# A change to a kernel

A Trainium2 kernel in raw Bass. Each change is traced through the code before it is run; then its result is given, and at the end why.

## The inputs

From the reference program:

~~~python
D_MODEL = 1024
BATCH = 1
SEQ = 256
DEPTH = 1
D_MIX = D_MODEL
D_POOL = D_MIX // 2
POOL_WINDOWS = (2, 4, 8, 16)
N_POOL_GROUPS = len(POOL_WINDOWS)
POOL_GROUP = D_POOL // N_POOL_GROUPS
D_ATTN = D_MIX - D_POOL
HEAD_DIM = 64
N_HEADS = D_ATTN // HEAD_DIM
DILATED_PATTERNS = ((128, 1), (512, 4), (2048, 16))
Q_BLOCK = 128
N_EXPERTS = 32
TOP_K = 4
D_EXPERT = D_MODEL
SWIGLU_LIMIT = 7.0
SWIGLU_ALPHA = 1.702
EPS = 1e-5
NEG_INF = -1e30
kernel_name = 'hybrid_pool_dilated_attn_moe'
_drawn_inputs = setup_inputs
def setup_inputs(seed: int = 0) -> dict:
    key = jax.random.key(seed)
    ks = jax.random.split(key, 14)
    f32 = jnp.float32
    d_in = D_POOL + 3 * D_ATTN
    nrm = lambda k, shape, scale: jax.random.normal(k, shape, f32) * scale
    return {
        'x': nrm(ks[0], (BATCH, SEQ, D_MODEL), 1.0),
        'g_mix': 1.0 + nrm(ks[1], (DEPTH, D_MODEL), 0.02),
        'w_in': nrm(ks[2], (DEPTH, D_MODEL, d_in), D_MODEL ** -0.5),
        'w_pool': nrm(ks[3], (DEPTH, N_POOL_GROUPS, POOL_GROUP, POOL_GROUP), POOL_GROUP ** -0.5),
        'pool_scale': 1.0 + nrm(ks[4], (DEPTH, D_POOL), 0.02),
        'w_out': nrm(ks[5], (DEPTH, D_MIX, D_MODEL), D_MIX ** -0.5),
        'g_ffn': 1.0 + nrm(ks[6], (DEPTH, D_MODEL), 0.02),
        'w_router': nrm(ks[7], (DEPTH, D_MODEL, N_EXPERTS), D_MODEL ** -0.5),
        'b_router': nrm(ks[8], (DEPTH, N_EXPERTS), 0.01),
        'w_gu': nrm(ks[9], (DEPTH, N_EXPERTS, D_MODEL, 2 * D_EXPERT), D_MODEL ** -0.5),
        'b_gu': nrm(ks[10], (DEPTH, N_EXPERTS, 2 * D_EXPERT), 0.01),
        'w_down': nrm(ks[11], (DEPTH, N_EXPERTS, D_EXPERT, D_MODEL), D_EXPERT ** -0.5),
        'b_down': nrm(ks[12], (DEPTH, N_EXPERTS, D_MODEL), 0.01),
        'g_final': 1.0 + nrm(ks[13], (D_MODEL,), 0.02),
    }
def setup_inputs(seed=0):
    import zlib
    import numpy as np
    out = dict(_drawn_inputs(seed))
    spreads = {}
    factors = {'b_gu': 8.0, 'b_down': 8.0, 'g_final': 2.745}
    for name, (base, spread) in spreads.items():
        noise = np.random.default_rng([zlib.crc32(name.encode()), seed]).standard_normal(out[name].shape)
        drawn = base * np.exp(spread * noise) if base else spread * noise
        out[name] = __import__('jax').numpy.asarray(drawn.astype(out[name].dtype))
    for name, factor in factors.items():
        out[name] = (out[name] * factor).astype(out[name].dtype)
    return out
~~~

## The kernel

This version passes the check below. Parts that the changes do not touch are left out, as marked.

~~~python
from contextlib import ExitStack
import concourse.bass as bass
import numpy as np
from concourse import mybir
F32 = mybir.dt.float32
F32R = mybir.dt.float32r
I32 = mybir.dt.int32
U32 = mybir.dt.uint32
ALU = mybir.AluOpType
ACT = mybir.ActivationFunctionType
AX = mybir.AxisListType
P = 128
T, D = 256, 1024
TT = T // P
DC = D // P
DP = 512
DA = 512
H, HD = 8, 64
WINDOWS = (2, 4, 8, 16)
PATTERNS = ((128, 1), (512, 4), (2048, 16))
E, K, FE = 32, 4, 1024
LIMIT, ALPHA, EPS = 7.0, 1.702, 1e-5
NEG = -1e30
SLOTS = 64
PAD = 16
# ... lines 26 to 39 stand in the diff
def constants():
    c = np.zeros((P, N_CONST), np.float32)
    def put(name, a):
        lo, hi = _AT[name]
        c[:a.shape[0], lo:hi] = a
    r = np.arange(P)
# ... lines 46 to 59 stand in the diff
                 w_gu, b_gu, w_down, b_down, g_final, consts, out):
    KB = 1024
    with ExitStack() as ctx:
        def sem(name):
            return ctx.enter_context(nc.semaphore(name))
# ... lines 65 to 67 left out
        def at(name, shape, dt, off):
            size = 4
            for s in shape[1:]:
                size *= s
            assert off + size <= arena_bytes, (name, off, size)
# ... lines 73 to 127 stand in the diff
            for s in shape[1:]:
                size *= s
            top[0] += (size + 31) // 32 * 32
            return at(name, shape, dt, top[0] - (size + 31) // 32 * 32)
# ... lines 132 to 142 stand in the diff
        scrap = small("scrap", [P, 1])
        top[0] = 197 * KB
        lg = small("lg", [P, TT, E])
        v8 = small("v8", [P, TT, 8])
        i8 = small("i8", [P, TT, 8], U32)
        i4 = small("i4", [P, TT, K])
        nv1 = small("nv1", [P, TT])
# ... lines 150 to 164 left out
        ps = ctx.enter_context(nc.psum_tensor("ps", [P, 8, 512], F32))
# ... lines 166 to 168 left out
        def c_(name, rows=P):
            lo, hi = _AT[name]
            return cst[0:rows, lo:hi]
        def bc(ap, *dims):
            return ap.broadcast_to(list(dims))
# ... lines 174 to 180 stand in the diff
        out_weighted, out_ready = sem("out_weighted"), [sem(f"out_ready{t}") for t in range(TT)]
        stored = sem("stored")
        squares, inv_ready, rstd_ready, scaled = sem("squares"), sem("inv_ready"), sem("rstd_ready"), sem("scaled")
# ... lines 184 to 202 stand in the diff
            sem("top_ready"), sem("exp4_done"), sem("mask_ready"), sem("ranked"), sem("comb_ready"),
            sem("comb_turned"))
        rounds_ready, ysc_zeroed, dispT_zeroed, comb2_zeroed = (
            sem("rounds_ready"), sem("ysc_zeroed"), sem("dispT_zeroed"), sem("comb2_zeroed"))
        unit_used = sem("unit_used")
        bias_turned, biasT_ready, bias_added = sem("bias_turned"), sem("biasT_ready"), sem("bias_added")
        gu_copied, outputs_ready = sem("gu_copied"), sem("outputs_ready")
        gu_turned, gate_clipped, up_clipped = sem("gu_turned"), sem("gate_clipped"), sem("up_clipped")
# ... lines 211 to 214 left out
        scattered, added, pair_taken = sem("scattered"), sem("added"), sem("pair_taken")
# ... lines 216 to 220 left out
        def buffer(half, k):
            return (half * ITER_U + PRE_U + k) % RAW
# ... lines 223 to 239 stand in the diff
                else:
                    u = first - GU_U
# ... lines 242 to 265 stand in the diff
            def iteration(j, half, last):
# ... lines 267 to 293 left out
        def _(pool):
            steps = [0]
            def link(ins):
                steps[0] += 1
                ins.then_inc(pool_step, 1)
                pool.wait_ge(pool_step, steps[0])
# ... lines 300 to 314 left out
            pool.tensor_tensor(mixT[:, 4:8, :], mixT[:, 4:8, :], uT[:, :, PAD:W], ALU.subtract).then_inc(pooled_ready, 1)
            pool.wait_ge(attended, 2)
            pool.memset(ysc[:, 0, :], 0.0).then_inc(ysc_zeroed, 1)
            pool.wait_ge(projected, 3)
            pool.memset(comb2[:], 0.0).then_inc(comb2_zeroed, 1)
            pool.memset(dispT[:, 1, :, :], 0.0).then_inc(dispT_zeroed, 1)
            pool.wait_ge(scaled, 2 * TT)
            pool.memset(ysc[:, 1, :], 0.0).then_inc(ysc_zeroed, 1)
            pool.wait_ge(rounds_ready, 1)
            last_pair = pool.snap(pool.value_load(further[0:1, 0:1], min_val=0, max_val=T // SLOTS - 1) * PAIRS + (PAIRS - 1))
            pool.wait_ge(gfin_loaded, 16)
            pool.wait_ge(added, last_pair * 4 + 6 + TT)
            pool.tensor_tensor(outs[:, 0, :], acc[:, 0, :], gfin[:], ALU.mult).then_inc(out_weighted, 1)
        @block.scalar
        def _(act):
# ... lines 330 to 386 stand in the diff
            def turned_scaled(t):
                act.wait_ge(h2_turned, 2 * t + 1)
                for c in range(4):
                    ins = act.activation(h2T[:, c, t * P:(t + 1) * P], ps[:, 4 + 2 * t, c * P:(c + 1) * P], ACT.Copy,
                                         scale=vecT[:, DC + 4 + c:DC + 5 + c])
                ins.then_inc(h2T_act, 1)
            def root(t):
                act.wait_ge(inv_ready, t + 2)
                act.activation(rs[:, t:t + 1], inv[:, t:t + 1], ACT.Sqrt).then_inc(rstd_ready, 1)
            sum_squares(0)
            turned_scaled(0)
            root(0)
            turned_scaled(1)
            sum_squares(1)
            root(1)
            act.activation(scrap[:], c_("ones")[:, 0:1], ACT.Exp)
            act.wait_ge(top_ready, 1)
# ... lines 404 to 409 stand in the diff
                               ps[:, M[job], :], ACT.Copy).then_inc(xT_ready, 1)
            def gu_copy(e, half, used):
# ... lines 412 to 414 left out
                act.activation(gu[:], ps[:, GU[half]:GU[half] + 2, :].rearrange("p a b -> p (a b)"),
                               ACT.Copy).then_inc(gu_copied, 1)
# ... lines 417 to 431 left out
            def iteration(i, last):
# ... lines 433 to 438 left out
                if not last:
                    gu_copy(i * 2 + 2, 0, used(i, 10))
                    sigmoid(i * 2 + 2)
                    y_copy(i, 1, used(i, 12))
                else:
                    act.activation(scrap[:], c_("ones")[:, 0:1], ACT.Sqrt)
                    act.wait_ge(unit_used, used(i, ITER_U - GU_U))
                    act.activation(ysc[0:SLOTS, 1, :], ps[0:SLOTS, Y[1], :], ACT.Copy).then_inc(outputs_ready, 1)
            with act.Fori(0, last_pair) as i:
                iteration(i, False)
            iteration(last_pair, True)
            for t in range(TT):
                act.wait_ge(added, last_pair * 4 + 6 + TT + 2 * t)
                act.activation(junk3[t][:], acc[:, t, :], ACT.Square, accum_out=ssq[:, t:t + 1]).then_inc(squares, 1)
            for t in range(TT):
                act.wait_ge(inv_ready, 4 + t)
                act.activation(rs[:, t:t + 1], inv[:, t:t + 1], ACT.Sqrt).then_inc(rstd_ready, 1)
            act.wait_ge(rstd_ready, 4)
            act.wait_ge(out_weighted, 1)
            act.activation(outs[:, 0, :], outs[:, 0, :], ACT.Copy, scale=rs[:, 0:1]).then_inc(out_ready[0], 1)
        @block.vector
        def _(dve):
            steps = [0]
            def link(ins):
# ... lines 463 to 518 stand in the diff
                                ps[:, 4 + n % 4, :]).then_inc(prT_dve, 1)
# ... lines 520 to 546 left out
            def normalise(t):
                dve.wait_ge(rstd_ready, t + 2)
                dve.scalar_tensor_tensor(out=h2[:, t, :], in0=acc[:, t, :], scalar=rs[:, t:t + 1], in1=gffn[:],
                                         op0=ALU.mult, op1=ALU.mult).then_inc(scaled, 1)
            def top(t):
                dve.wait_ge(logits, t + 1)
                link(dve.scalar_tensor_tensor(out=lg[:, t, :], in0=ps[:, t, 0:E], scalar=rs[:, t:t + 1],
                                              in1=brt[:], op0=ALU.mult, op1=ALU.add))
                link(dve.max(v8[:, t, :], lg[:, t, :]))
                link(dve.max_index(i8[:, t, :], v8[:, t, :], lg[:, t, :]))
            add_mixer(0, 0, 2, 1).then_inc(added, 1)
# ... lines 558 to 563 stand in the diff
            add_mixer(1, 1, 2, 3).then_inc(added, 1)
# ... lines 565 to 569 left out
            dve.tensor_scalar(nv1[:], v8[:, :, 0], -1.0, None, ALU.mult).then_inc(top_ready, 1)
# ... lines 571 to 616 left out
            link(dve.tensor_scalar(over[:], c_("limits"), most[:, 0:1], None, ALU.is_lt))
# ... lines 618 to 677 left out
            dve.wait_ge(rstd_ready, 5)
            dve.tensor_scalar(outs[:, 1, :], outs[:, 1, :], rs[:, 1:2], None, ALU.mult).then_inc(out_ready[1], 1)
        @block.tensor
        def _(pe):
            def mm(out_, lhsT, rhs, start=True, stop=True, shared=False):
                return pe.matmul(out_, lhsT, rhs, start=start, stop=stop, skip_group_check=shared)
# ... lines 684 to 741 stand in the diff
                    rows = slice((h % 2) * HD, (h % 2 + 1) * HD)
                    per = 512 // keys
# ... lines 744 to 778 stand in the diff
                    out_ = ps[:, bank + h // 4, (h % 4) * (HD + 1):(h % 4 + 1) * (HD + 1)]
                    for kb in range(tile + 1):
# ... lines 781 to 802 stand in the diff
            project(0, 1, range(4, DC)).then_inc(projected, 1)
            project(1, 0, range(4, DC)).then_inc(projected, 1)
# ... lines 805 to 828 left out
            for m in range(DC):
                for h in range(2):
                    col = 2 * m + h
                    src = bgu[:, h * FE:(h + 1) * FE].rearrange("e (u q r) -> e u r q", q=P, r=4)[:, m // 4, m % 4, :]
# ... lines 833 to 850 left out
            def gu_unit(half, c, s, value):
# ... lines 852 to 854 left out
                for b in range(2):
# ... lines 856 to 862 stand in the diff
                pe.wait_ge(raw_loaded[s], value)
                for r in range(4):
                    m = 4 * u + r
# ... lines 866 to 872 stand in the diff
                for m in range(DC):
                    ins = pe.transpose(ps[:, M[m // 4], (m % 4) * P:(m % 4 + 1) * P],
                                       gu[:].rearrange("p (u q r) -> p u r q", q=P, r=4)[:, m // 4, m % 4, :], c_("ident"))
                ins.then_inc(gu_turned, 1)
            def scatter(t):
                for h in range(2):
                    rows = slice(h * SLOTS, (h + 1) * SLOTS)
                    for a in range(2):
                        ins = mm(ps[:, M[h], :], dispT[rows, a, t, :], ysc[rows, a, :], start=a == 0, stop=a == 1)
                    ins.then_inc(scattered, 1)
            pe.wait_ge(disp_ready, 1)
            pe.wait_ge(scaled, 2 * TT)
            gather(0)
            gather(1)
            for c in range(DC):
                pe.wait_ge(xT_ready, c // 4 + 1)
# ... lines 889 to 973 left out
~~~

## The check

Each version is built for the chip and then run in the instruction-level simulator with its race detector on. The run must end, and the outputs must be finite and agree with the reference within bounds. A version can fail by a data race, a semaphore race, a deadlock, NaN or inf, wrong values, a read of memory that it has not written, or a refusal by the build. The simulator fills memory that was never written with NaN and refuses most reads of bytes that still belong to an earlier tile.

## Change 1, to the kernel above

~~~diff
--- before.py
+++ after.py
@@ -26,14 +26,16 @@
 N_IN = DP + 3 * DA
 UW = 2048
 RAW = 8
+PLACE = (4, 5, 2, 3, 6, 7, 0, 1)
+HALF = N_IN // 2
 GU_U, DN_U = 4, 2
 EARLY = RAW - GU_U
 ITER_U = 2 * (GU_U + DN_U)
 PRE_U = GU_U
 PAIRS = E // 2
 _AT, _n = {}, 0
-for _name, _w in (("ident", P), ("earlier", P), ("ones", P), ("stack", SLOTS), ("slots", SLOTS), ("experts", E),
-                  ("limits", 4), ("count0", P), ("count1", 2 * P), ("invcount", 4 * PAD)):
+for _name, _w in (("ident", P), ("earlier", P), ("ones", P), ("slots", SLOTS), ("experts", E),
+                  ("limits", 4), ("lncount0", P), ("lncount1", 2 * P), ("invcount", 4 * PAD)):
     _AT[_name] = (_n, _n + _w)
     _n += _w
 N_CONST = _n
@@ -46,14 +48,14 @@
     put("ident", np.eye(P))
     put("earlier", r[:, None] < r[None, :])
     put("ones", np.ones((P, P)))
-    put("stack", np.concatenate([np.eye(SLOTS)] * 2))
     put("slots", np.tile(np.arange(SLOTS), (P, 1)))
     put("experts", np.tile(np.arange(E), (P, 1)))
     put("limits", np.tile([SLOTS, 2 * SLOTS, 3 * SLOTS, T], (P, 1)))
     diff = np.arange(T)[:, None] - np.arange(T)[None, :]
     seen = sum(((diff >= 0) & (diff % d == 0) & (diff // d <= w // d)).astype(np.float32) for w, d in PATTERNS)
-    put("count0", seen[:P, :P])
-    put("count1", seen[P:])
+    lncount = np.where(seen > 0, np.log(np.maximum(seen, 1)), NEG)
+    put("lncount0", lncount[:P, :P])
+    put("lncount1", lncount[P:])
     put("invcount", np.tile(np.concatenate([1.0 / np.minimum(np.arange(PAD) + 1.0, w) for w in WINDOWS]), (P, 1)))
     return c
 def hybrid_layer(nc, x, g_mix, w_in, w_pool, pool_scale, w_out, g_ffn, w_router, b_router,
@@ -73,55 +75,51 @@
             return nc.alloc_sbuf_tensor_at(name, shape, dt, offset=base + off)
         W = PAD + T
         raw = at("raw", [P, RAW, 2, UW], F32, 0)
-        acc = at("acc", [P, TT, D], F32, 144 * KB)
-        h2 = at("h2", [P, TT, D], F32, 152 * KB)
-        xT = at("xT", [P, DC, 2, SLOTS], F32, 160 * KB)
-        gu = at("gu", [P, FE], F32, 164 * KB)
-        gate = at("gate", [P, DC, SLOTS], F32, 168 * KB)
-        lin = at("lin", [P, DC, SLOTS], F32, 170 * KB)
-        sig = at("sig", [P, DC, SLOTS], F32, 172 * KB)
-        actT = at("actT", [P, 2, DC, SLOTS], F32, 176 * KB)
-        biased = at("biased", [P, DC, 2, SLOTS], F32, 180 * KB)
-        ysc = at("ysc", [P, 2, 512], F32, 184 * KB)
-        disp = at("disp", [P, TT, 2, SLOTS], F32, 189 * KB)
-        gated = at("gated", [P, TT, 2, 2, SLOTS], F32, 190 * KB)
-        dispT = at("dispT", [P, 2, TT, P], F32, 192 * KB)
-        comb2 = at("comb2", [P, TT, P], F32, 194 * KB)
-        biasT = at("biasT", [P, 2 * DC, E], F32, 195 * KB)
+        acc = at("acc", [P, TT, D], F32, 160 * KB)
+        xT = at("xT", [P, DC, 2, SLOTS], F32, 136 * KB)
+        gu = at("gu", [P, FE], F32, 140 * KB)
+        gate = at("gate", [P, DC, SLOTS], F32, 144 * KB)
+        lin = at("lin", [P, DC, SLOTS], F32, 146 * KB)
+        sig = at("sig", [P, DC, SLOTS], F32, 148 * KB)
+        actT = at("actT", [P, 2, DC, SLOTS], F32, 150 * KB)
+        biased = at("biased", [P, DC, 2, SLOTS], F32, 154 * KB)
+        dispT = at("dispT", [P, 2, TT, P], F32, 158 * KB)
+        ysc = at("ysc", [P, 2, 512], F32, 176 * KB)
+        biasT = at("biasT", [P, 2 * DC, E], F32, 180 * KB)
+        comb2 = at("comb2", [P, TT, P], F32, 182 * KB)
+        h2 = at("h2", [P, TT, D], F32, 184 * KB)
+        disp = at("disp", [P, TT, 2, SLOTS], F32, 192 * KB + 256)
+        gated = at("gated", [P, TT, 2, 2, SLOTS], F32, 193 * KB + 256)
         gfin = at("gfin", [P, D], F32, 128 * KB)
-        outs = at("outs", [P, TT, D], F32, 132 * KB)
-        junk3 = [at(f"junk3{t}", [P, D], F32, (152 + 4 * t) * KB) for t in range(TT)]
-        win = at("win", [P, DC, N_IN], F32, 0)
-        wsp = [at(f"wsp{n}", [P, 2, UW], F32R, off * KB) for n, off in enumerate((64, 80))]
-        hTh = at("hTh", [P, DC, T], F32R, 96 * KB)
-        hTl = at("hTl", [P, DC, T], F32R, 104 * KB)
-        wout = at("wout", [P, DC, D], F32, 112 * KB)
-        qT = at("qT", [P, 4, T], F32, 64 * KB)
-        kT = at("kT", [P, 4, T], F32, 68 * KB)
-        xr = at("xr", [P, TT, D], F32, 152 * KB)
-        sm1 = at("sm1", [P, H, 2 * P], F32, 152 * KB)
-        junk2 = [at(f"junk2{t}", [P, D], F32, (152 + 4 * t) * KB) for t in range(TT)]
-        junk = [at(f"junk{t}", [P, D], F32, (160 + 4 * t) * KB) for t in range(TT)]
-        pr1 = at("pr1", [P, H, 2 * P], F32, 160 * KB)
-        h2T = at("h2T", [P, DC, T], F32, 160 * KB)
-        sm0 = at("sm0", [P, H, P], F32, 168 * KB)
-        yat = at("yat", [P, TT, DA], F32, 168 * KB)
-        onehot = at("onehot", [P, TT, K, E], F32, 168 * KB)
-        weighted = at("weighted", [P, TT, K, E], F32, 169 * KB)
-        wpool = at("wpool", [P, 4, P], F32, 172 * KB)
-        neg0 = at("neg0", [P, P], F32, 174 * KB)
-        neg1 = at("neg1", [P, 2 * P], F32, 174 * KB + 512)
-        vecs = at("vecs", [2 * DC + 4, P], F32, 175 * KB + 512)
-        pr0 = at("pr0", [P, H, P], F32, 172 * KB)
-        gffn = at("gffn", [P, D], F32, 172 * KB)
-        uT = at("uT", [P, 4, W], F32, 176 * KB)
-        wsA = at("wsA", [P, 4, W], F32, 176 * KB + 16 * W)
-        wsB = at("wsB", [P, 4, W], F32, 176 * KB + 32 * W)
-        assert 48 * W <= 13 * KB
-        prT = at("prT", [P, 3 * H, P], F32, 176 * KB)
-        bgu = at("bgu", [E, 2 * FE], F32, 176 * KB)
-        mixT = at("mixT", [P, DC, T], F32, 189 * KB)
+        outs = at("outs", [P, TT, D], F32, 168 * KB)
+        junk3 = [at(f"junk3{t}", [P, D], F32, (184 + 4 * t) * KB) for t in range(TT)]
+        win = at("win", [P, 2, DC, HALF], F32, 0)
+        winl = at("winl", [P, 2, DC, HALF], F32R, 0)
+        winh = at("winh", [P, 2, DC, HALF], F32R, 64 * KB)
+        wout = at("wout", [P, DC, D], F32, 128 * KB)
+        hTh = at("hTh", [P, DC, T], F32R, 168 * KB)
+        hTl = at("hTl", [P, DC, T], F32R, 176 * KB)
+        junk = [at(f"junk{t}", [P, D], F32, (128 + 4 * t) * KB) for t in range(TT)]
+        diag = at("diag", [P, TT, P], F32, 136 * KB)
+        vecs = at("vecs", [2 * DC + 4, P], F32, 137 * KB)
+        mixT = at("mixT", [P, DC, T], F32, 0)
+        wsA = at("wsA", [P, 4, W], F32, 8 * KB)
+        wsB = at("wsB", [P, 4, W], F32, 8 * KB + 16 * W)
+        sm1 = at("sm1", [P, H, 2 * P], F32, 16 * KB + 512)
+        yat = at("yat", [P, TT, DA], F32, 16 * KB + 512)
+        sm0 = at("sm0", [P, H, P], F32, 24 * KB + 512)
+        wpool = at("wpool", [P, 4, P], F32, 28 * KB + 512)
+        uT = at("uT", [P, 4, W], F32, 184 * KB)
+        qT = at("qT", [P, 4, T], F32, 188 * KB + 256)
+        kT = at("kT", [P, 4, T], F32, 192 * KB + 256)
+        gffn = at("gffn", [P, D], F32, 192 * KB + 256)
         vau = at("vau", [P, TT, H, HD + 1], F32, 197 * KB)
+        prT = at("prT", [P, 3 * H, P], F32, 168 * KB)
+        bgu = at("bgu", [E, 2 * FE], F32, 168 * KB)
+        junk2 = [at(f"junk2{t}", [P, D], F32, (184 + 4 * t) * KB) for t in range(TT)]
+        h2T = at("h2T", [P, DC, T], F32, 128 * KB)
+        onehot = at("onehot", [P, TT, K, E], F32, 154 * KB)
+        weighted = at("weighted", [P, TT, K, E], F32, 155 * KB)
         top = [0]
         def small(name, shape, dt=F32):
             size = 4
@@ -132,11 +130,13 @@
         top[0] = 197 * KB + 4 * TT * H * (HD + 1)
         cst = small("cst", [P, N_CONST])
         wrt = small("wrt", [P, DC, E])
+        rsb = small("rsb", [P, T])
         brt = small("brt", [P, E])
         vecT = small("vecT", [P, 2 * DC + 4])
         ssq = small("ssq", [P, TT])
         inv = small("inv", [P, TT])
         rs = small("rs", [P, TT])
+        rsq = small("rsq", [P, TT])
         mxs = small("mxs", [P, 2, H])
         nmx = small("nmx", [P, 2, H])
         rden = small("rden", [P, 2, H])
@@ -174,7 +174,8 @@
         x_loaded = [sem(f"x_loaded{t}") for t in range(TT)]
         raw_loaded = [sem(f"raw_loaded{s}") for s in range(RAW)]
         win_loaded = [sem(f"win_loaded{c}") for c in range(DC)]
-        const_loaded, vec_loaded, wout_loaded = sem("const_loaded"), sem("vec_loaded"), sem("wout_loaded")
+        ident_loaded, const_loaded, vec_loaded, wout_loaded = (
+            sem("ident_loaded"), sem("const_loaded"), sem("vec_loaded"), sem("wout_loaded"))
         wpool_loaded, router_loaded = sem("wpool_loaded"), sem("router_loaded")
         bgu_loaded, bdown_loaded = sem("bgu_loaded"), sem("bdown_loaded")
         gffn_loaded, gfin_loaded = sem("gffn_loaded"), sem("gfin_loaded")
@@ -184,19 +185,20 @@
         dve_step, pool_step = sem("dve_step"), sem("pool_step")
         vec_turned, vec_ready = sem("vec_turned"), sem("vec_ready")
         x_turned, hTh_ready, hTl_ready = sem("x_turned"), sem("hTh_ready"), sem("hTl_ready")
-        win_high, win_low, ymix_dve = sem("win_high"), sem("win_low"), sem("ymix_dve")
-        u_summed, qk_summed = sem("u_summed"), sem("qk_summed")
+        win_high, win_low, ymix_dve = (
+            [sem(f"win_high{h}") for h in range(2)], [sem(f"win_low{h}") for h in range(2)], sem("ymix_dve"))
+        diag_ready, rsb_turned, rsb_ready = sem("diag_ready"), sem("rsb_turned"), sem("rsb_ready")
+        q_summed, u_summed, k_summed = sem("q_summed"), sem("u_summed"), sem("k_summed")
         win_used, q_ready, k_ready, u_ready, v_ready = (
             sem("win_used"), sem("q_ready"), sem("k_ready"), sem("u_ready"), sem("v_ready"))
         windows_summed, means_ready = sem("windows_summed"), sem("means_ready")
         pads_ready, pooled_ready, ypool_done, ypool_ready = (
             sem("pads_ready"), sem("pooled_ready"), sem("ypool_done"), sem("ypool_ready"))
-        scores, masked, max_ready, exp_done, probs = (
-            sem("scores"), sem("masked"), sem("max_ready"), sem("exp_done"), sem("probs"))
+        scores, masked, max_ready, exp_done = sem("scores"), sem("masked"), sem("max_ready"), sem("exp_done")
         probs_turned, prT_act, prT_dve, attended, yat_ready, yat_turned, ymix_ready = (
             sem("probs_turned"), sem("prT_act"), sem("prT_dve"), sem("attended"), sem("yat_ready"),
             sem("yat_turned"), sem("ymix_ready"))
-        half_projected, half_added = sem("half_projected"), sem("half_added")
+        half_added = sem("half_added")
         projected, h2_turned, h2T_act, h2T_dve, logits = (
             sem("projected"), sem("h2_turned"), sem("h2T_act"), sem("h2T_dve"), sem("logits"))
         top_ready, exp4_done, mask_ready, ranked, comb_ready, comb_turned = (
@@ -223,17 +225,21 @@
         block = ctx.enter_context(nc.Block())
         @block.sync
         def _(sp):
+            sp.dma_start(cst[:, 0:P], consts[:, 0:P]).then_inc(ident_loaded, 16)
             for t in range(TT):
                 sp.dma_start(acc[:, t, :], x[0, t * P:(t + 1) * P, :]).then_inc(x_loaded[t], 16)
-            sp.dma_start(cst[:], consts).then_inc(const_loaded, 16)
             for c in range(DC):
-                sp.dma_start(win[:, c, :], w_in[0, c * P:(c + 1) * P, :]).then_inc(win_loaded[c], 16)
-            sp.dma_start(wpool[:], w_pool[0].rearrange("g c d -> c g d")).then_inc(wpool_loaded, 16)
-            sp.dma_start(wout[:], w_out[0].rearrange("(c p) n -> p c n", p=P)).then_inc(wout_loaded, 16)
+                sp.dma_start(win[:, :, c, :], w_in[0, c * P:(c + 1) * P, :].rearrange("p (h n) -> p h n", h=2)).then_inc(
+                    win_loaded[c], 16)
+                if c == 1:
+                    sp.dma_start(cst[:, P:N_CONST], consts[:, P:N_CONST]).then_inc(const_loaded, 16)
             sp.dma_start(wrt[:], w_router[0].rearrange("(c p) e -> p c e", p=P)).then_inc(router_loaded, 16)
             sp.dma_start(brt[:], b_router.broadcast_to([P, E])).then_inc(router_loaded, 16)
+            sp.wait_ge(rsb_turned, 1)
+            sp.wait_ge(squares, 2)
+            sp.dma_start(wout[:], w_out[0].rearrange("(c p) n -> p c n", p=P)).then_inc(wout_loaded, 16)
             def load(e, first, s):
-                dst = raw[:, s].rearrange("p r n -> p (r n)")
+                dst = raw[:, PLACE[s]].rearrange("p r n -> p (r n)")
                 if first < GU_U:
                     src = w_gu[0, bass.ds(e, 1), 2 * first * P:2 * (first + 1) * P, :].rearrange(
                         "a (p r) n -> p (a r n)", r=2)
@@ -242,24 +248,26 @@
                     src = w_down[0, bass.ds(e, 1), 4 * u * P:4 * (u + 1) * P, :].rearrange(
                         "a (p r) n -> p (a r n)", r=4)
                 sp.dma_start(dst, src).then_inc(raw_loaded[s], 16)
-            for c in range(PRE_U):
-                sp.wait_ge(win_low, 2 * c + 2)
-                load(0, c, c)
-            sp.wait_ge(win_used, DC)
+            sp.wait_ge(u_summed, 1)
+            load(0, 0, 0)
+            load(0, 1, 1)
+            sp.dma_start(wpool[:], w_pool[0].rearrange("g c d -> c g d")).then_inc(wpool_loaded, 16)
+            sp.wait_ge(win_used, 1)
+            load(0, 2, 2)
+            load(0, 3, 3)
+            load(1, 0, 4)
             load(1, 1, 5)
-            load(1, 2, 6)
             sp.wait_ge(scores, 2)
-            load(1, 0, 4)
-            sp.wait_ge(probs_turned, 6)
             sp.dma_start(gffn[:], g_ffn.broadcast_to([P, D])).then_inc(gffn_loaded, 16)
-            sp.wait_ge(half_projected, 1)
-            load(1, 3, 7)
             sp.wait_ge(attended, 2)
             sp.dma_start(bgu[:], b_gu[0]).then_inc(bgu_loaded, 16)
             sp.wait_ge(ysc_zeroed, 1)
             for h in range(2):
                 sp.dma_start(ysc[h * SLOTS:h * SLOTS + E, 0, :], b_down[0, :, h * 512:(h + 1) * 512]).then_inc(bdown_loaded, 16)
             sp.wait_ge(projected, 3)
+            load(1, 2, 6)
+            load(1, 3, 7)
+            sp.wait_ge(logits, 2)
             sp.dma_start(gfin[:], g_final.rearrange("(a n) -> a n", a=1).broadcast_to([P, D])).then_inc(gfin_loaded, 16)
             sp.wait_ge(rounds_ready, 1)
             last_two = sp.snap(sp.value_load(further[0:1, 0:1], min_val=0, max_val=T // SLOTS - 1) * (PAIRS // 2) + (PAIRS // 2 - 1))
@@ -330,57 +338,68 @@
             act.dma_start(vecs[0:DC, :], g_mix.rearrange("a (c p) -> (a c) p", p=P)).then_inc(vec_loaded, 16)
             act.dma_start(vecs[DC:DC + 4, :], pool_scale.rearrange("a (c p) -> (a c) p", p=P)).then_inc(vec_loaded, 16)
             act.dma_start(vecs[DC + 4:2 * DC + 4, :], g_ffn.rearrange("a (c p) -> (a c) p", p=P)).then_inc(vec_loaded, 16)
-            act.wait_ge(const_loaded, 16)
-            act.activation(scrap[:], c_("ones")[:, 0:1], ACT.Sqrt)
-            for t in range(TT):
-                act.wait_ge(x_loaded[t], 16)
-            for t in range(TT):
-                act.activation(junk[t][:], acc[:, t, :], ACT.Square, accum_out=ssq[:, t:t + 1]).then_inc(squares, 1)
-            act.wait_ge(inv_ready, 1)
-            act.activation(rs[:], inv[:], ACT.Sqrt).then_inc(rstd_ready, 1)
-            def win_part(c):
-                act.wait_ge(win_loaded[c], 16)
-                if c >= 2:
-                    act.wait_ge(win_used, c - 1)
-                act.activation(wsp[c % 2][:, 0, :], win[:, c, :], ACT.Copy).then_inc(win_high, 1)
-            win_part(0)
-            act.wait_ge(vec_ready, 1)
-            for b in range(4):
+            act.wait_ge(ident_loaded, 16)
+            act.activation(scrap[:], c_("ident")[:, 0:1], ACT.Sqrt)
+            def win_part(h, c):
+                if h == 0:
+                    act.wait_ge(win_loaded[c], 16)
+                act.activation(winh[:, h, c, :], win[:, h, c, :], ACT.Copy).then_inc(win_high[h], 1)
+            def turned_high(b):
                 act.wait_ge(x_turned, b + 1)
                 for c in (2 * b, 2 * b + 1):
                     ins = act.activation(hTh[:, c, :], ps[:, b, (c % 2) * T:(c % 2 + 1) * T], ACT.Copy,
                                          scale=vecT[:, c:c + 1])
                 ins.then_inc(hTh_ready, 1)
-            for c in range(1, DC):
-                win_part(c)
-            act.wait_ge(u_summed, 1)
-            act.activation(uT[:, :, PAD:W], ps[:, 4:6, :].rearrange("p a (b t) -> p (a b) t", b=2),
-                           ACT.Copy).then_inc(u_ready, 1)
-            act.wait_ge(qk_summed, 1)
-            act.activation(qT[:].rearrange("p c t -> p (c t)"), ps[:, 0:2, :].rearrange("p a b -> p (a b)"),
+            act.wait_ge(vec_ready, 1)
+            turned_high(0)
+            win_part(0, 0)
+            turned_high(1)
+            turned_high(2)
+            turned_high(3)
+            win_part(0, 1)
+            for t in range(TT):
+                act.wait_ge(x_loaded[t], 16)
+                act.activation(junk[t][:], acc[:, t, :], ACT.Square, accum_out=ssq[:, t:t + 1]).then_inc(squares, 1)
+            win_part(1, 0)
+            win_part(0, 2)
+            act.wait_ge(inv_ready, 1)
+            act.activation(rs[:], inv[:], ACT.Sqrt).then_inc(rstd_ready, 1)
+            win_part(1, 1)
+            for c in range(3, DC):
+                win_part(0, c)
+                win_part(1, c - 1)
+            win_part(1, DC - 1)
+            act.activation(scrap[:], c_("ident")[:, 0:1], ACT.Exp)
+            act.wait_ge(q_summed, 1)
+            act.activation(qT[:].rearrange("p c t -> p (c t)"), ps[:, 6:8, :].rearrange("p a b -> p (a b)"),
                            ACT.Copy).then_inc(q_ready, 1)
-            def exps(tile, pr, sm):
+            def exps(tile, sm):
                 act.wait_ge(max_ready, tile + 1)
                 for s in range(H):
-                    ins = act.activation(pr[:, s, :], sm[:, s, :], ACT.Exp, bias=nmx[:, tile, s:s + 1])
+                    ins = act.activation(sm[:, s, :], sm[:, s, :], ACT.Exp, bias=nmx[:, tile, s:s + 1])
                 ins.then_inc(exp_done, 1)
             act.wait_ge(windows_summed, 1)
             for g, w in enumerate(WINDOWS):
                 ins = act.activation(mixT[:, 4 + g, PAD:T], (wsA, wsB)[g % 2][:, g, 2 * PAD:W], ACT.Copy, scale=1.0 / w)
             ins.then_inc(means_ready, 1)
-            exps(0, pr1, sm1)
-            act.wait_ge(ypool_done, 1)
-            for g in range(4):
-                ins = act.activation(mixT[:, g, :], ps[:, 6 + g // 2, (g % 2) * T:(g % 2 + 1) * T], ACT.Copy,
-                                     scale=vecT[:, DC + g:DC + g + 1])
-            ins.then_inc(ypool_ready, 1)
-            exps(1, pr0, sm0)
+            exps(0, sm1)
+            exps(1, sm0)
+            act.wait_ge(win_used, 1)
+            act.activation(vau[:, 1, :, 0:HD], ps[:, 3, :].rearrange("p (h d) -> p h d", h=H), ACT.Copy,
+                           scale=rs[:, 1:2]).then_inc(v_ready, 1)
             for n in (0, 2, 4):
                 act.wait_ge(probs_turned, n + 1)
                 act.activation(prT[:, 4 * n:4 * n + 4, :].rearrange("p a b -> p (a b)"), ps[:, 4 + n % 4, :],
                                ACT.Copy).then_inc(prT_act, 1)
+                if n == 2:
+                    act.wait_ge(ypool_done, 1)
+                    for g in range(4):
+                        ins = act.activation(mixT[:, g, :], ps[:, g // 2, (g % 2) * T:(g % 2 + 1) * T], ACT.Copy,
+                                             scale=vecT[:, DC + g:DC + g + 1])
+                    ins.then_inc(ypool_ready, 1)
             act.wait_ge(yat_turned, 1)
             act.activation(mixT[:, 4:6, :].rearrange("p a b -> p (a b)"), ps[:, 6, :], ACT.Copy).then_inc(ymix_ready, 1)
+            act.activation(scrap[:], c_("ident")[:, 0:1], ACT.Sqrt)
             def sum_squares(t):
                 act.wait_ge(added, 1 + t)
                 act.activation(junk2[t][:], acc[:, t, :], ACT.Square, accum_out=ssq[:, t:t + 1]).then_inc(squares, 1)
@@ -404,6 +423,7 @@
             for t in range(TT):
                 act.activation(e4[:, t, :], v8[:, t, 0:K], ACT.Exp, bias=nv1[:, t:t + 1],
                                accum_out=s4[:, t:t + 1]).then_inc(exp4_done, 1)
+            act.activation(scrap[:], c_("ident")[:, 0:1], ACT.Sigmoid)
             def gather_copy(job, count):
                 act.wait_ge(gathered, count)
                 act.activation(xT[:, 4 * job:4 * job + 4].rearrange("p c e s -> p (c e s)"),
@@ -463,56 +483,67 @@
                 steps[0] += 1
                 ins.then_inc(dve_step, 1)
                 dve.wait_ge(dve_step, steps[0])
-            dve.wait_ge(const_loaded, 16)
-            dve.tensor_scalar(neg0[:], c_("count0"), 0.0, NEG, ALU.is_equal, ALU.mult)
-            link(dve.tensor_scalar(neg1[:], c_("count1"), 0.0, NEG, ALU.is_equal, ALU.mult))
-            dve.wait_ge(squares, 2)
-            link(dve.tensor_scalar(inv[:], ssq[:], 1.0 / D, EPS, ALU.mult, ALU.add))
-            dve.reciprocal(inv[:], inv[:]).then_inc(inv_ready, 1)
-            dve.wait_ge(rstd_ready, 1)
-            for t in range(TT):
-                dve.tensor_scalar(xr[:, t, :], acc[:, t, :], rs[:, t:t + 1], None, ALU.mult).then_inc(scaled, 1)
             dve.wait_ge(vec_turned, 1)
             dve.tensor_copy(vecT[:], ps[:, 7, 0:2 * DC + 4]).then_inc(vec_ready, 1)
             dve.wait_ge(vec_ready, 1)
-            def win_rest(c):
-                dve.wait_ge(win_high, c + 1)
-                dve.tensor_tensor(wsp[c % 2][:, 1, :], win[:, c, :], wsp[c % 2][:, 0, :].bitcast(F32),
-                                  ALU.subtract).then_inc(win_low, 1)
-            win_rest(0)
-            for b in range(4):
+            def win_rest(h, c):
+                dve.wait_ge(win_high[h], c + 1)
+                dve.tensor_tensor(winl[:, h, c, :], win[:, h, c, :], winh[:, h, c, :].bitcast(F32),
+                                  ALU.subtract).then_inc(win_low[h], 1)
+            def turned_low(b):
                 dve.wait_ge(hTh_ready, b + 1)
                 for c in (2 * b, 2 * b + 1):
                     ins = dve.scalar_tensor_tensor(
                         out=hTl[:, c, :], in0=ps[:, b, (c % 2) * T:(c % 2 + 1) * T], scalar=vecT[:, c:c + 1],
                         in1=hTh[:, c, :].bitcast(F32), op0=ALU.mult, op1=ALU.subtract)
                 ins.then_inc(hTl_ready, 1)
-            for c in range(1, DC):
-                win_rest(c)
-            dve.wait_ge(qk_summed, 1)
-            dve.tensor_copy(kT[:].rearrange("p c t -> p (c t)"),
-                            ps[:, 2:4, :].rearrange("p a b -> p (a b)")).then_inc(k_ready, 1)
-            dve.wait_ge(win_used, DC)
+            turned_low(0)
+            win_rest(0, 0)
+            turned_low(1)
+            turned_low(2)
+            turned_low(3)
+            win_rest(0, 1)
+            dve.wait_ge(squares, 2)
+            link(dve.tensor_scalar(inv[:], ssq[:], 1.0 / D, EPS, ALU.mult, ALU.add))
+            dve.reciprocal(inv[:], inv[:]).then_inc(inv_ready, 1)
+            win_rest(1, 0)
+            win_rest(0, 2)
+            dve.wait_ge(rstd_ready, 1)
+            dve.tensor_scalar(rsq[:], rs[:], HD ** -0.5, None, ALU.mult)
             for t in range(TT):
-                ins = dve.tensor_copy(vau[:, t, :, 0:HD], ps[:, 6 + t, :].rearrange("p (h d) -> p h d", h=H))
-            ins.then_inc(v_ready, 1)
-            def mask_and_max(n, sm, bank, neg, keys):
+                ins = dve.tensor_scalar(diag[:, t, :], c_("ident"), rs[:, t:t + 1], None, ALU.mult)
+            ins.then_inc(diag_ready, 1)
+            win_rest(1, 1)
+            for c in range(3, DC):
+                win_rest(0, c)
+                if c == 3:
+                    dve.wait_ge(rsb_turned, 1)
+                    dve.tensor_copy(rsb[:], ps[:, 2, 0:T]).then_inc(rsb_ready, 1)
+                win_rest(1, c - 1)
+            win_rest(1, DC - 1)
+            def by_rstd(out_, bank):
+                return dve.tensor_tensor(out_, ps[:, bank:bank + 2, :].rearrange("p a (b t) -> p (a b) t", b=2),
+                                         bc(rsb[:].rearrange("p (a t) -> p a t", a=1), P, 4, T), ALU.mult)
+            dve.wait_ge(rsb_ready, 1)
+            dve.wait_ge(u_summed, 1)
+            by_rstd(uT[:, :, PAD:W], 4).then_inc(u_ready, 1)
+            dve.wait_ge(k_summed, 1)
+            by_rstd(kT[:], 0).then_inc(k_ready, 1)
+            def mask_and_max(n, sm, bank, lncount, keys):
                 dve.wait_ge(scores, n + 1)
                 dve.scalar_tensor_tensor(
                     out=sm[:], in0=ps[:, bank:bank + H * keys // 512, :].rearrange("p a (b k) -> p (a b) k", k=keys),
-                    scalar=HD ** -0.5, in1=bc(neg[:].rearrange("p (a k) -> p a k", a=1), P, H, keys),
+                    scalar=rsq[:, 1 - n:2 - n], in1=bc(c_(lncount).rearrange("p (a k) -> p a k", a=1), P, H, keys),
                     op0=ALU.mult, op1=ALU.add).then_inc(masked, 1)
                 dve.wait_ge(masked, n + 1)
                 link(dve.tensor_reduce(mxs[:, n, :], sm[:], AX.X, ALU.max))
                 dve.tensor_scalar(nmx[:, n, :], mxs[:, n, :], -1.0, None, ALU.mult).then_inc(max_ready, 1)
-            def times_count(n, pr, count, keys):
-                dve.wait_ge(exp_done, n + 1)
-                dve.tensor_tensor(pr[:], pr[:], bc(c_(count).rearrange("p (a k) -> p a k", a=1), P, H, keys),
-                                  ALU.mult).then_inc(probs, 1)
-            mask_and_max(0, sm1, 0, neg1, 2 * P)
-            mask_and_max(1, sm0, 4, neg0, P)
-            times_count(0, pr1, "count1", 2 * P)
-            times_count(1, pr0, "count0", P)
+            dve.wait_ge(const_loaded, 16)
+            mask_and_max(0, sm1, 4, "lncount1", 2 * P)
+            mask_and_max(1, sm0, 0, "lncount0", P)
+            dve.wait_ge(win_used, 1)
+            dve.tensor_scalar(vau[:, 0, :, 0:HD], ps[:, 2, :].rearrange("p (h d) -> p h d", h=H), rs[:, 0:1], None,
+                              ALU.mult).then_inc(v_ready, 1)
             for n in (1, 3, 5):
                 dve.wait_ge(probs_turned, n + 1)
                 dve.tensor_copy(prT[:, 4 * n:4 * n + 4, :].rearrange("p a b -> p (a b)"),
@@ -558,6 +589,7 @@
             add_mixer(1, 0, 1, 2).then_inc(half_added, 1)
             dve.wait_ge(gffn_loaded, 16)
             dve.wait_ge(router_loaded, 32)
+            dve.wait_ge(const_loaded, 16)
             turned_scaled(0)
             inverse_tile(0, 2)
             normalise(0)
@@ -684,58 +716,55 @@
             def stay_awake(n, bank=3):
                 for _ in range(n):
                     mm(ps[:, bank, :], c_("ident"), cst[:, 0:512])
-            pe.wait_ge(const_loaded, 16)
-            stay_awake(2)
+            pe.wait_ge(ident_loaded, 16)
+            for _ in range(8):
+                mm(ps[:, 4, 0:P], c_("ident"), c_("ident"))
             pe.wait_ge(vec_loaded, 48)
             pe.transpose(ps[:, 7, 0:2 * DC + 4], vecs[:], c_("ident", 2 * DC + 4)[:, 0:2 * DC + 4]).then_inc(vec_turned, 1)
-            def turn(src, done):
-                for c in range(DC):
-                    for t in range(TT):
-                        ins = pe.transpose(ps[:, c // 2, (c % 2) * T + t * P:(c % 2) * T + (t + 1) * P],
-                                           src[:, t, c * P:(c + 1) * P], c_("ident"))
-                    if c % 2:
-                        ins.then_inc(done, 1)
-            pe.wait_ge(scaled, 2)
-            turn(xr, x_turned)
-            def by_channel(c, bank, column):
-                wh, wl = wsp[c % 2][:, 0, :], wsp[c % 2][:, 1, :]
+            for t in range(TT):
+                pe.wait_ge(x_loaded[t], 16)
+            for c in range(DC):
+                for t in range(TT):
+                    ins = pe.transpose(ps[:, c // 2, (c % 2) * T + t * P:(c % 2) * T + (t + 1) * P],
+                                       acc[:, t, c * P:(c + 1) * P], c_("ident"))
+                if c % 2:
+                    ins.then_inc(x_turned, 1)
+            def by_channel(c, bank, h, column):
                 first, last = c == 0, c == DC - 1
                 for j in range(4):
                     o = ps[:, bank + j // 2, (j % 2) * T:(j % 2 + 1) * T]
                     cols = slice(column + j * P, column + (j + 1) * P)
-                    mm(o, wh[:, cols], hTh[:, c, :], start=first and j % 2 == 0, stop=False, shared=True)
-                    mm(o, wh[:, cols], hTl[:, c, :], start=False, stop=False, shared=True)
-                    ins = mm(o, wl[:, cols], hTh[:, c, :], start=False, stop=last, shared=True)
+                    mm(o, winh[:, h, c, cols], hTh[:, c, :], start=first and j % 2 == 0, stop=False, shared=True)
+                    mm(o, winh[:, h, c, cols], hTl[:, c, :], start=False, stop=False, shared=True)
+                    ins = mm(o, winl[:, h, c, cols], hTh[:, c, :], start=False, stop=last, shared=True)
                 return ins
-            def by_token(c):
-                wh, wl = wsp[c % 2][:, 0, :], wsp[c % 2][:, 1, :]
+            def by_token(c, h, column):
                 first, last = c == 0, c == DC - 1
                 for t in range(TT):
-                    o, cols, tok = ps[:, 6 + t, :], slice(DP + 2 * DA, N_IN), slice(t * P, (t + 1) * P)
-                    mm(o, hTh[:, c, tok], wh[:, cols], start=first, stop=False)
-                    mm(o, hTh[:, c, tok], wl[:, cols], start=False, stop=False)
-                    ins = mm(o, hTl[:, c, tok], wh[:, cols], start=False, stop=last)
+                    o, cols, tok = ps[:, 2 + t, :], slice(column, column + DA), slice(t * P, (t + 1) * P)
+                    mm(o, hTh[:, c, tok], winh[:, h, c, cols], start=first, stop=False)
+                    mm(o, hTh[:, c, tok], winl[:, h, c, cols], start=False, stop=False)
+                    ins = mm(o, hTl[:, c, tok], winh[:, h, c, cols], start=False, stop=last)
                 return ins
+            pe.wait_ge(vec_ready, 1)
             for c in range(DC):
-                if c < 2:
-                    pe.wait_ge(hTl_ready, 1)
-                pe.wait_ge(win_low, c + 1)
-                u = by_channel(c, 4, 0)
-                if c == 0:
-                    pe.wait_ge(vec_ready, 1)
-                    by_token(c)
-                    pe.wait_ge(hTl_ready, 4)
-                by_channel(c, 0, DP)
-                qk = by_channel(c, 2, DP + DA)
-                if c == DC - 1:
-                    u.then_inc(u_summed, 1)
-                    qk.then_inc(qk_summed, 1)
-                (by_token(c) if c else qk).then_inc(win_used, 1)
-            pe.wait_ge(q_ready, 1)
-            pe.wait_ge(k_ready, 1)
-            for n, (bank, keys) in enumerate(((0, 2 * P), (4, P))):
-                if n == 1:
-                    pe.wait_ge(u_ready, 1)
+                pe.wait_ge(hTl_ready, c // 2 + 1)
+                pe.wait_ge(win_low[0], c + 1)
+                q = by_channel(c, 6, 0, DP)
+                u = by_channel(c, 4, 0, 0)
+                if c == 4:
+                    pe.wait_ge(const_loaded, 16)
+                    pe.wait_ge(diag_ready, 1)
+                    for t in range(TT):
+                        ins = mm(ps[:, 2, t * P:(t + 1) * P], c_("ones"), diag[:, t, :])
+                    ins.then_inc(rsb_turned, 1)
+            q.then_inc(q_summed, 1)
+            u.then_inc(u_summed, 1)
+            for c in range(DC):
+                pe.wait_ge(win_low[1], c + 1)
+                k = by_channel(c, 0, 1, 0)
+            k.then_inc(k_summed, 1)
+            def score(n, bank, keys):
                 tile = 1 - n
                 for h in range(H):
                     s = (h % 2) * 4 + h // 2
@@ -744,35 +773,40 @@
                     ins = mm(ps[:, bank + s // per, (s % per) * keys:(s % per + 1) * keys],
                              qT[rows, h // 2, tile * P:(tile + 1) * P], kT[rows, h // 2, 0:keys])
                 ins.then_inc(scores, 1)
-            pe.wait_ge(pooled_ready, 1)
-            pe.wait_ge(wpool_loaded, 16)
-            pe.wait_ge(v_ready, 1)
-            for g in range(4):
-                ins = mm(ps[:, 6 + g // 2, (g % 2) * T:(g % 2 + 1) * T], wpool[:, g, :], mixT[:, 4 + g, :])
-            ins.then_inc(ypool_done, 1)
+            pe.wait_ge(rsb_ready, 1)
+            for c in range(DC):
+                if c == 2:
+                    pe.wait_ge(q_ready, 1)
+                    pe.wait_ge(u_ready, 1)
+                    pe.wait_ge(k_ready, 1)
+                    score(0, 4, 2 * P)
+                    score(1, 0, P)
+                v = by_token(c, 1, DA)
+            v.then_inc(win_used, 1)
             def project(t, n, chunks):
                 for c in chunks:
                     ins = mm(ps[:, 2 * t + n, :], mixT[:, c, t * P:(t + 1) * P],
                              wout[:, c, n * 512:(n + 1) * 512], start=c == 0, stop=c == DC - 1)
                 return ins
-            pe.wait_ge(ypool_ready, 1)
-            pe.wait_ge(wout_loaded, 16)
-            pe.wait_ge(masked, 1)
-            project(0, 0, range(4))
-            project(0, 1, range(4))
-            pe.wait_ge(probs, 1)
-            pe.wait_ge(masked, 2)
-            for n in range(6):
-                if n == 4:
-                    project(1, 0, range(2))
-                    pe.wait_ge(probs, 2)
-                    pe.wait_ge(prT_act, 1)
-                if n == 5:
-                    pe.wait_ge(prT_dve, 1)
+            def turn_probs(n):
                 for j in range(4):
-                    src = pr0[:, 4 * (n - 4) + j, :] if n >= 4 else pr1[:, 2 * n + j // 2, (j % 2) * P:(j % 2 + 1) * P]
+                    src = sm0[:, 4 * (n - 4) + j, :] if n >= 4 else sm1[:, 2 * n + j // 2, (j % 2) * P:(j % 2 + 1) * P]
                     ins = pe.transpose(ps[:, 4 + n % 4, j * P:(j + 1) * P], src, c_("ident"))
                 ins.then_inc(probs_turned, 1)
+            pe.wait_ge(exp_done, 1)
+            for n in range(4):
+                turn_probs(n)
+            pe.wait_ge(pooled_ready, 1)
+            pe.wait_ge(wpool_loaded, 16)
+            pe.wait_ge(masked, 2)
+            for g in range(4):
+                ins = mm(ps[:, g // 2, (g % 2) * T:(g % 2 + 1) * T], wpool[:, g, :], mixT[:, 4 + g, :])
+            ins.then_inc(ypool_done, 1)
+            pe.wait_ge(exp_done, 2)
+            pe.wait_ge(prT_act, 1)
+            turn_probs(4)
+            pe.wait_ge(prT_dve, 1)
+            turn_probs(5)
             def attend(tile, bank):
                 for h in range(H):
                     s = (h % 2) * 4 + h // 2
@@ -781,22 +815,26 @@
                         src = 2 * s + kb if tile else 2 * H + s
                         ins = mm(out_, prT[:, src, :], vau[:, kb, h, :], start=kb == 0, stop=kb == tile)
                 ins.then_inc(attended, 1)
-            project(1, 0, range(2, 4))
             pe.wait_ge(prT_act, 2)
             pe.wait_ge(prT_dve, 2)
             pe.wait_ge(pads_ready, 2)
+            pe.wait_ge(v_ready, 2)
             attend(1, 6)
             pe.wait_ge(prT_act, 3)
             pe.wait_ge(prT_dve, 3)
             attend(0, 4)
-            project(1, 1, range(2))
+            pe.wait_ge(ypool_ready, 1)
+            pe.wait_ge(wout_loaded, 16)
+            project(0, 0, range(4))
+            project(0, 1, range(4))
             pe.wait_ge(yat_ready, 2)
             for j in range(4):
                 for t in range(TT):
                     ins = pe.transpose(ps[:, 6 + j // 2, (j % 2) * T + t * P:(j % 2) * T + (t + 1) * P],
                                        yat[:, t, j * P:(j + 1) * P], c_("ident"))
             ins.then_inc(yat_turned, 1)
-            project(1, 1, range(2, 4)).then_inc(half_projected, 1)
+            project(1, 0, range(4))
+            project(1, 1, range(4))
             pe.wait_ge(ymix_ready, 1)
             pe.wait_ge(ymix_dve, 1)
             project(0, 0, range(4, DC))
@@ -856,7 +894,7 @@
                     for h in range(2):
                         col = h * FE + b * 512
                         ins = mm(ps[h * SLOTS:(h + 1) * SLOTS, GU[half] + b, :], xT[:, c, half, :],
-                                 raw[:, s, r, col:col + 512], start=c == 0, stop=c == DC - 1)
+                                 raw[:, PLACE[s], r, col:col + 512], start=c == 0, stop=c == DC - 1)
                 if r == 1:
                     ins.then_inc(unit_used, 1)
             def down_unit(half, u, s, value):
@@ -866,7 +904,7 @@
                     for h in range(2):
                         col = r % 2 * D + h * 512
                         ins = mm(ps[h * SLOTS:(h + 1) * SLOTS, Y[half], :], actT[:, half, m, :],
-                                 raw[:, s, r // 2, col:col + 512], start=m == 0, stop=m == DC - 1)
+                                 raw[:, PLACE[s], r // 2, col:col + 512], start=m == 0, stop=m == DC - 1)
                 ins.then_inc(unit_used, 1)
             def turn_gu(e):
                 pe.wait_ge(gu_copied, e + 1)
~~~

### Trace

1. Hunks in order.
   - Constants: `PLACE` and `HALF` added; `stack` dropped; `count0/1` become `lncount0/1`.
   - Arena: most buffers move. `win/winl` take 0–64 KB, `winh` 64–128 KB, `wout` 128–160 KB. `xr`, `wsp`, `pr0/1`, `neg0/1` go; `diag`, `rsb`, `rsq` arrive.
   - Semaphores: `ident_loaded`, `diag_ready`, `rsb_turned`, `rsb_ready`, `q_summed`, `k_summed` are new; `win_high/low` are per half; `probs`, `half_projected`, `qk_summed` go.
   - SP: new load order; raw slots pass through `PLACE`.
   - ACT: win copies by half, q copy, exps in place, v copy of tile 1, table preloads.
   - DVE: the `xr` scaling loop goes; `rsb`, `by_rstd` and log-count masks arrive.
   - PE: x is transposed unscaled; banks are q 6–7, u 4–5, k 0–1, v 2–3, rsb in 2.
   - `gu_unit` and `down_unit` index `raw` by `PLACE[s]`.

2. Raw slots against the weights. One slot is 2·2048·4 = 16 KB. `load(0,0,0)` and `load(0,1,1)` go to places 4 and 5, 64–96 KB, which is `winh` half 0. The preceding `sp.wait_ge(u_summed, 1)` rides on the last half-0 matmul, and the Trainium skill says matmuls complete in program order. DVE's read of `winh` is behind `win_low[0]`, which PE awaited. Slots 2–5 go to places 2, 3, 6, 7 (32–64 and 96–128 KB), after `win_used`, placed on the last v matmul. Slots 6 and 7 go to 0–32 KB after `projected` 3, past the `mixT` reads. These loads are ordered.

3. In-place split. ACT copies `win` to `winh` and increments `win_high[h]`; DVE waits `win_high[h] >= c+1`, then writes `winl` onto the same `win` bytes. For h=1 ACT has no load wait, but `win_part(1,c)` always follows `win_part(0,c)`, which waits `win_loaded[c]`: the first call is (1,0) after (0,0), a middle one (1,4) after (0,5), the last (1,7) after (0,7). Covered.

4. 128–160 KB. `junk`, `diag` (136 KB) and `vecs` (137 KB) lie under `wout`. SP waits `rsb_turned` 1 and `squares` 2. The PE reads of `vecs` and `diag` precede `rsb_turned`; both junk writes precede `squares` 2. Nothing older survives the load.

5. Does rsb hit a live bank? At c=4 PE holds `hTl_ready` ≥ 3, so DVE has finished b=2, which is bank 2; ACT's read of it is earlier through `hTh_ready`. Later v enters bank 2 behind `pe.wait_ge(rsb_ready, 1)`. k enters banks 0–1 after `hTl_ready` 4. The vec transpose in bank 7 is drained before q by `pe.wait_ge(vec_ready, 1)`.

6. Scores between v chunks. At c=2, v groups are open in banks 2 and 3. `score(0, 4, 2 * P)` fills banks 4–7 after `q_ready` and `u_ready`; `score(1, 0, P)` fills 0–1 after `k_ready`. A `start` clears only its own bank and quadrants, so the v sums survive.

7. Later PSUM reuse. Probability turns enter 4–7 behind `exp_done` 1, hence after `masked` 1. ypool enters 0–1 after `masked` 2. Turns 4 and 5 await `prT_act` 1 and `prT_dve` 1. Attention enters 6–7 and 4–5 after counts 2 and 3. `project(0, ...)` waits `ypool_ready`; `project(1, ...)` uses banks 2–3 after `v_ready` 2. The order is explicit.

8. Arithmetic. `ones.T @ diag` gives rstd of token t in every row. u and k are multiplied by it along the free dimension, v by `rs` per token partition, and q through `rsq[:, 1-n:2-n]` with tile 1−n. Adding log counts before exp equals multiplying by counts. Columns: half 0 is u at 0 and q at 512; half 1 is k at 0 and v at 512.

9. Constants. ACT waits `ident_loaded`; DVE's ident read follows `vec_turned`, which PE issued after `ident_loaded`. PE waits `const_loaded` before `ones`; DVE before `lncount`. Whether an unprinted line names `stack`, or clears the pads of `wsA` (now at 8 KB, under `win`) early, cannot be seen.

10. Space. Small tiles from 197 KB: 201728 + 4160 (`vau`) + 3744 (`cst`) + 1024 (`wrt`) + 1024 (`rsb`) + 128 + 96 + four of 32 + three of 64 + 32 = 212256 bytes. 208 KB is 212992. The declared arena size is not printed; no refusal is established.

11. Waits and increments lost with removed blocks. The deleted DVE loop reads `dve.tensor_scalar(xr[:, t, :], acc[:, t, :], rs[:, t:t + 1], None, ALU.mult).then_inc(scaled, 1)`, for two values of t. Its direct consumer `pe.wait_ge(scaled, 2)` is deleted too. Has `scaled` other consumers?

12. It has two, both printed and outside every hunk: Pool's `pool.wait_ge(scaled, 2 * TT)` before the second `ysc` memset, and PE's `pe.wait_ge(scaled, 2 * TT)` before `gather(0)`. With TT = 2 each needs 4. The remaining printed producer is `normalise(t)`, one increment per token tile. Previously `scaled` went 0→2 from `xr` and 2→4 from `normalise(0)` and `normalise(1)`, making 4 mean that h2 is complete. Now it goes 0→1→2 and stops.

13. Could an unseen line supply two more? The old threshold fits exactly 2 + 2; an extra increment would have let the old wait pass before h2 was whole. Nor does the diff add `.then_inc(scaled, ...)` anywhere, so the total falls by 2 whatever the left-out lines hold.

14. Consequence. PE stays at the gather, so the `gathered` count that ACT's `gather_copy` awaits never comes, `xT_ready` never rises and `unit_used` stays still. Pool likewise never reaches its `rounds_ready` wait. No engine can raise `scaled` again.

15. Are other counts shifted? `squares` is still 2 and then one per tile; `inv_ready` 1 and then t+2; `rstd_ready` 1 and then t+2. `half_projected` lost its increment and its only printed wait together. Only `scaled` lost increments while waits stayed.

16. Ranking. The `scaled` shortfall is certain on every schedule. The visible accesses before it are ordered by steps 2–7; the unseen pad handling is the remaining way for a race to come earlier. Forecast: the run reaches the expert stage and hangs, with PE and Pool waiting for `scaled` 4 while it stands at 2.

Verdict before the run: it deadlocks (chance of passing: 3 in 100).

### Result

The version deadlocked.

~~~text
DeadlockException: Deadlock detected!
simulate(): machine quiescent with 63 timeline(s) still parked — deadlock:
  core 0 I-1308: parked on SemWait { wait: SyncWait { sync_type: semaphore, id: 145, ant_name: Some("win_low0"), wait_mode: sem_ge_imm, wait_value: Some(5), wait_reg: None }, receive_overhead_ns: 29 }
  core 0 I-1325: parked on DeviceA
~~~

## Trying a fix

The message shows a wait on `win_low0` for 5; the second line is cut. Only PE's half-0 loop waits that count, at c=4. DVE increments `win_low[0]` once per `win_rest(0, c)`, so c=3 gives 4. The changed DVE block at `if c == 3:` then waits `rsb_turned` 1, but PE issues that only at c=4, after its wait for 5. Neither can go on. The repair can put `win_rest(0, 4)` before the DVE wait; moving the block to c=4 keeps PE's broadcast and its waits as they are. Separately, steps 11 to 14 hold: `scaled` now ends at 2, from `normalise`, while Pool and PE wait for 4. Both thresholds become TT, which again means that h2 is whole.

~~~diff
--- before.py
+++ after.py
@@ -327,5 +327,5 @@
             pool.memset(comb2[:], 0.0).then_inc(comb2_zeroed, 1)
             pool.memset(dispT[:, 1, :, :], 0.0).then_inc(dispT_zeroed, 1)
-            pool.wait_ge(scaled, 2 * TT)
+            pool.wait_ge(scaled, TT)
             pool.memset(ysc[:, 1, :], 0.0).then_inc(ysc_zeroed, 1)
             pool.wait_ge(rounds_ready, 1)
@@ -517,5 +517,5 @@
             for c in range(3, DC):
                 win_rest(0, c)
-                if c == 3:
+                if c == 4:
                     dve.wait_ge(rsb_turned, 1)
                     dve.tensor_copy(rsb[:], ps[:, 2, 0:T]).then_inc(rsb_ready, 1)
@@ -920,5 +920,5 @@
                     ins.then_inc(scattered, 1)
             pe.wait_ge(disp_ready, 1)
-            pe.wait_ge(scaled, 2 * TT)
+            pe.wait_ge(scaled, TT)
             gather(0)
             gather(1)
~~~

DVE now raises `win_low0` to 5 before it waits, and PE's c=4 block needs only `const_loaded` and the earlier `diag_ready`, so that cycle is gone. The `scaled` waits match the two `normalise` increments. No bytes move. The risk lies in left-out lines: Pool's handling of pads in the moved buffers and another wait on `scaled`. The first fault stopped the run early, so a pass is likely but not assured. Chance of passing: 72 in 100.

The patched version failed with a data race.

~~~text
RaceCondition: Single-core race (core 0)
WRITE(scrap_110) without proper synchronization with prior op WRITE(scrap_110) which is Activation instruction #76, but this WRITE is only synchronized with Activation instructions through #75.
Prior Instruction I-653 : ACT Activation out=[dt.float32@scrap_110_set:[[1, 128], [1, 1]]] in=[dt.float32@cst_98_set+256:[[932, 128], [1, 1]], 0, 1, 0] func=ActivationFunctionType.Exp 
Current Instruction I-657 : ACT Activation out=[dt.float32@scrap_110_set:[[1, 128], [1, 1]]] in=[dt.float32@cst_98_set:[[932, 128], [1, 1]], 0, 1, 0] func=ActivationFunctionType.Sigmoid 
~~~

### A second try, on top of the first

The first fault is gone: ACT got past the half-0 loop to its top-4 block, and a fault that it hid shows. The run does not yet test PE's `scaled` threshold. Both instructions named write `scrap`: I-653, Activation #76, is the old Exp of `ones` after `root(1)`, and I-657 is the Sigmoid of `ident` that the change added. Between them ACT waits only for `top_ready`, then issues two `e4` activations. DVE raises `top_ready` after awaiting `root(1)`, just before the Exp, which matches "through #75"; the Exp itself increments nothing. A repair that keeps both writes on the same `scrap` bytes must confirm completion through #76. The two `e4` activations follow it on the in-order engine and raise `exp4_done` once each, so a wait for TT supplies that and keeps the preload.

~~~diff
--- before.py
+++ after.py
@@ -424,4 +424,5 @@
                 act.activation(e4[:, t, :], v8[:, t, 0:K], ACT.Exp, bias=nv1[:, t:t + 1],
                                accum_out=s4[:, t:t + 1]).then_inc(exp4_done, 1)
+            act.wait_ge(exp4_done, TT)
             act.activation(scrap[:], c_("ident")[:, 0:1], ACT.Sigmoid)
             def gather_copy(job, count):
~~~

ACT waits only for its own two earlier increments, so no new cycle arises, and the count is 2 as TT is. The Sigmoid is then ordered behind the Exp. The later Sqrt write of `scrap` follows `xT_ready`, PE's work and `unit_used`, which cover the Sigmoid. What remains open is the expert stage: its reads of the new `PLACE` slots and of the zeroed buffers and PE's `scaled` threshold have not been exercised, and left-out lines take part there. Chance of passing: 77 in 100.

The patched version passed the check.

The patched version passed, so the crossed waits are gone and both `scaled` waits are met; it was not run on a chip. The patch cures both reported faults but adds more order than needed: `exp4_done` 1 already lies behind the Exp, so TT also holds the Sigmoid for the second `e4` activation. No printed line reads `scrap`, so in the printed code its race could not change an output. The second try's reading that DVE awaits `root(1)` before `top_ready` rests partly on left-out lines. The first try's "steps 11 to 14 hold" is too wide: the count of `scaled` holds, but step 14 has PE reach the gather, and it did not. The two `scaled` edits were not run alone.

## Why change 1 failed

The rules come from the code and the check. A queue meets its waits in program order, so no increment placed after a wait can release it. Before the change, DVE's split loop held no wait on PE. A chip would hang too (not run): the Trainium skill's hang page names unsatisfiable semaphore waits as a cause.

For `scrap`, the detector wants a later write ordered by a completion that the engine has awaited, even on the same engine. Before the change, no second write followed the Exp until the last iteration, long after semaphores had covered it.

The trace in hindsight. The outcome was reached by a wrong cause. Steps 12 to 14 decided it on `scaled`: 2 increments against waits for 4. That shortfall is real, but the first run never got there.

Step 14, "PE stays at the gather", is false: PE parked earlier, in the first projection. Step 16, "the run reaches the expert stage", is false for the same reason. Its claim that the unseen pad handling is "the remaining way for a race to come earlier" is false too: the printed Sigmoid write of `scrap` raced ahead of the gather. For that reason "The visible accesses before it are ordered by steps 2–7" is false as well. Step 1 listed the table preloads and no step checked their output. Step 5 took PE's `c == 4` for banks only and never matched it with DVE's `c == 3`.

The byte sum in step 10 recounts to 212256, and the build went through. Step 13's inference is supported by the pass with both waits at `TT`. The open pad question of step 9 brought no failure in the patched version.

To carry over. When one engine's wait is placed inside a loop whose later trips feed the other engine, count both sides: the producer's trip must need no more increments than the consumer has issued before its wait (here 5 against 4). Check added throwaway writes as well: where two of them on ACT share a scratch output, the engine needs, before the second, an explicit drain or an awaited completion of the first or of a later activation in the same in-order queue.
